# A change to a kernel

A Trainium2 kernel in Tile. Each change is traced through the code before it is run; then its result is given, and at the end why.

## The inputs

From the reference program:

~~~python
D_MODEL = 1024
BATCH = 1
SEQ = 256
DEPTH = 2
N_A_LAYERS = DEPTH // 2
N_B_LAYERS = DEPTH - N_A_LAYERS
EPS = 1e-6
PLE_DIM = 256
D_FF = ((8 * D_MODEL // 3 + 255) // 256) * 256
A_KEY_DIM = 128
A_HEADS = D_MODEL // A_KEY_DIM
A_VAL_DIM = D_MODEL // A_HEADS
A_WIDTH = A_HEADS * A_KEY_DIM
A_CHUNK = 64
B_HEADS = 16
B_NOPE = 128
B_ROPE = 64
B_VDIM = 128
B_Q_LORA = 512
B_KV_LORA = 256
Q_BLOCK = 128
ROPE_THETA = 10000.0
HEAD_DIM = 64
MOBA_HEADS = D_MODEL // (2 * HEAD_DIM)
NSA_HEADS = D_MODEL // (2 * HEAD_DIM)
NSA_KV_GROUPS = 2
NSA_HPG = NSA_HEADS // NSA_KV_GROUPS
MOBA_BLOCK = 256
MOBA_TOPK = 3
CMP_LEN = 32
CMP_STRIDE = 16
SLC_BLOCK = 64
SLC_TOPN = 16
WINDOW = 512
Q_CHUNK = 128
RMS_EPS = 1e-6
NEG = -1e9
FORCE_BONUS = 1e4
MOBA_W = MOBA_HEADS * HEAD_DIM
NSA_W = NSA_HEADS * HEAD_DIM
KV_W = NSA_KV_GROUPS * HEAD_DIM
SPLITS = [MOBA_W] * 4 + [NSA_W] + [KV_W] * 6 + [3 * NSA_HEADS] + [NSA_W]
D_IN = sum(SPLITS)
_drawn_inputs = setup_inputs
def setup_inputs(seed=0):
    out = dict(first_inputs(seed))
    for name, value in second_inputs(seed + 1).items():
        if name != "x":
            out[name + "_2"] = value
    return out
def setup_inputs(seed=0):
    import zlib
    import numpy as np
    out = dict(_drawn_inputs(seed))
    spreads = {}
    factors = {'a_out_gain': 4.461,
     'kv_norm_in': 8.0,
     'kv_latent_norm': 8.0,
     'b_q_norm': 8.0,
     'b_ada_2': 2.849,
     'pe_k_2': 8.0}
    for name, (base, spread) in spreads.items():
        noise = np.random.default_rng([zlib.crc32(name.encode()), seed]).standard_normal(out[name].shape)
        drawn = base * np.exp(spread * noise) if base else spread * noise
        out[name] = __import__('jax').numpy.asarray(drawn.astype(out[name].dtype))
    for name, factor in factors.items():
        out[name] = (out[name] * factor).astype(out[name].dtype)
    return out
~~~

## The kernel

This version passes the check below. Parts that the changes do not touch are left out, as marked.

~~~python
import math
from contextlib import ExitStack, contextmanager
import numpy as np
import concourse.bass as bass
import concourse.tile as tile
from concourse import bass_isa
from concourse import mybir
from concourse._compat import with_exitstack
F32 = mybir.dt.float32
F32R = mybir.dt.float32r
BF = mybir.dt.bfloat16
I32 = mybir.dt.int32
AF = mybir.ActivationFunctionType
OP = mybir.AluOpType
AX = mybir.AxisListType
D = 1024
FF = 2816
EPS = 1e-6
BIG = 2.0 ** 100
NEGM = -1e30
# ... lines 21 to 27 stand in the diff
    1036831949, 1033475085, 1030116802, 1026341397, 1023510243, 1019364175, 1016180025, 1012562930,
    1008981770, 1005959600, 1001931932, 998911607, 995049016, 991652109, 988353832, 984533390,
    981668463, 977573004, 974350870, 970790693, 967166816, 964208661, 960132947, 957076594]
C_DIST, C_DISTC, C_OKC, C_INVF, C_SGN, C_ID, C_MASK, C_COLS = (
    0, 384, 414, 416, 417, 418, 546, 1314)
def constants():
    c = np.zeros((128, C_COLS), np.float32)
    p = np.arange(128)
    c[:, C_ID:C_ID + 128] = np.eye(128)
    s, t = p[:, None], p[None, :]
    for i, m in enumerate((1, 2, 4, 8, 16)):
        c[:, C_MASK + 128 * i:C_MASK + 128 * (i + 1)] = (
            (s // (2 * m) == t // (2 * m)) & (s % (2 * m) < m) & (t % (2 * m) >= m))
    c[:, C_MASK + 640:C_MASK + 768] = s == t
    for m in (32, 64):
        c[:, C_MASK + 512:C_MASK + 640] += (
            (s // (2 * m) == t // (2 * m)) & (s % (2 * m) < m) & (t % (2 * m) >= m))
    q, k = p[:, None], p[None, :]
    c[:, C_DIST:C_DIST + 128] = c[:, C_DIST + 256:C_DIST + 384] = np.where(q >= k, q - k, BIG)
    c[:, C_DIST + 128:C_DIST + 256] = q + 128 - k
# ... lines 48 to 55 left out
class Step:
    __slots__ = ("load", "tok", "joint", "first", "grp")
    def __init__(self, load, tok, joint, first, grp):
        self.load, self.tok, self.joint, self.first, self.grp = load, tok, joint, first, grp
class Builder:
    def __init__(self, ctx, tc, a, stop=None):
        self.tc, self.nc, self.a, self.stop = tc, tc.nc, a, stop
        pool = lambda n, b, **k: ctx.enter_context(tc.tile_pool(name=n, bufs=b, **k))
        self.const = pool("const", 1)
        self.rawp = pool("raw", 3)
        self.whip = pool("whi", 7)
        self.wlop = pool("wlo", 7)
        self.t4p = pool("t4", 15)
        self.t2p = pool("t2", 5)
        self.h32p = pool("h32", 2)
        self.junkp = pool("junk", 1)
        self.t1p = pool("t1", 3)
        self.pp = pool("P", 4)
        self.ptp = pool("PT", 2)
        self.biasp = pool("bias", 2)
        self.smallp = pool("small", 12)
        self.miscp = pool("misc", 1)
# ... lines 78 to 84 stand in the diff
        return self.t4p.tile([128, 1024], dt, name=name, tag="t4")
    def t4v(self, k, dt=F32, name="t4"):
        return self.t4(dt, name).rearrange("p (k n) -> p k n", k=k)
    def t4hl(self, name):
        return [self.t4v(4, F32R, name) for _ in range(2)]
    def t2(self, dt=F32, name="t2"):
        return self.t2p.tile([128, 512], dt, name=name, tag="t2")
    def t1(self, dt=F32, name="t1"):
        return self.t1p.tile([128, 256], dt, name=name, tag="t1")
    def prob(self):
        return self.pp.tile([128, 416], F32, name="P", tag="P")
    def small(self, n, name="sm"):
        return self.smallp.tile([128, 16], F32, name=name, tag="sm")[:, :n]
    def acc(self):
        return self.accp.tile([128, 512], F32, name="acc", tag="acc")
    def att(self):
        return self.attp.tile([128, 512], F32, name="att", tag="att")
    def tr(self):
        return self.attp.tile([128, 512], F32, name="tr", tag="att")
    def unit(self, parts, nk, n, order=None, spare=False, pool=False):
        nc = self.nc
        raw = self.rawp.tile([128, 2048], F32, name="raw", tag="raw")[:, :nk * n].rearrange("p (k n) -> p k n", k=nk)
        for view, ap in parts:
            nc.sync.dma_start(out=view(raw), in_=ap)
        if self.then:
            self.then()
            self.then = None
        per = max(1, 1024 // n)
        out = []
        for k in range(0, nk, per):
            m = min(per, nk - k)
            hl = [p.tile([128, 1024], F32R, name=g, tag=g)[:, :m * n].rearrange("p (k n) -> p k n", k=m)
                  for p, g in (((self.t4p, "t4"),) * 2 if spare else ((self.whip, "whi"), (self.wlop, "wlo")))]
            for src, dst in order or [(lambda r: r,) * 2]:
                x = src(raw[:, k:k + m])
                nc.scalar.copy(out=dst(hl[0]), in_=x)
                (nc.gpsimd if pool else nc.vector).tensor_tensor(out=dst(hl[1]), in0=x, in1=dst(hl[0]), op=OP.subtract)
            out += [[x[:, i] for x in hl] for i in range(m)]
        return out
    def kunit(self, w, k0, nk, c0, n, **how):
        ap = w[k0 * 128:(k0 + nk) * 128, c0:c0 + n].rearrange("(k p) n -> p k n", p=128)
        return self.unit([(lambda r: r, ap)], nk, n, **how)
    @staticmethod
    def cols(w, s):
        return [x[:, s] for x in w]
    def mm3(self, out, l, r, first, last):
        self.poll()
        self.clock += 3 * (r[0].free_size() + 32)
        for i, (x, y) in enumerate(((0, 0), (0, 1), (1, 0))):
            self.nc.tensor.matmul(out, lhsT=l[x], rhs=r[y], start=first and i == 0, stop=last and i == 2)
    def mm(self, out, l, r, start=True, stop=True):
        self.clock += 4 * r.free_size() * max(l.shape[0], 64) * max(l.free_size(), 64) // 128 ** 2
        self.nc.tensor.matmul(out, lhsT=l, rhs=r, start=start, stop=stop)
    def add(self, load=None, tok=None, joint=None, first=None):
        self.steps.append(Step(load, tok, joint, first, self.grp))
    @contextmanager
    def group(self, on=True):
        self.ngrp += 1
        keep, self.grp = self.grp, self.ngrp if on else self.grp
        yield
        self.grp = keep
    def later(self, fn, age=1):
        self.dq.append([age, fn])
# ... lines 148 to 153 stand in the diff
        keep, self.inside = self.inside, True
# ... lines 155 to 164 stand in the diff
        self.dq = [[d[0] - 1, d[1]] for d in self.dq if d[0] > 0]
        for _, fn in due:
            fn()
    def weave(self, main, extra):
        keep, self.steps = self.steps, []
        main()
        ms, self.steps = self.steps, []
        extra()
        es, n = self.steps, len(ms) - 4
        self.steps = keep
        k = 0
        for i, m in enumerate(ms):
            self.steps.append(m)
            while k < len(es) and (k + 1) * n <= (i + 1) * len(es) + n // 2:
                self.steps.append(es[k])
                k += 1
    def flush(self):
        st, W, wait = self.steps, {}, []
        n = len(st)
        def load(j):
            if j < n:
                W[j] = st[j].load() if st[j].load else None
# ... lines 187 to 201 left out
        for j in range(AHEAD):
            load(j)
        for i in range(n):
            g = st[i].grp
# ... lines 206 to 209 left out
            load(i + AHEAD)
            wait.append(i)
            last = g is not None and (i + 1 == n or st[i + 1].grp != g)
            while wait and (last or len(wait) > LAG) and (last or g is None or st[wait[0]].grp != g):
# ... lines 214 to 220 left out
        self.until(lambda: not self.jobs)
# ... lines 222 to 266 left out
    def after(self, t, g, nxt):
# ... lines 268 to 274 left out
        if nxt == "final":
            if t == 0 and g == 0:
                self.fn = self.t4(name="fn")
                nc.scalar.dma_start(out=self.fn, in_=self.a["final_norm"][None, :].to_broadcast([128, D]))
            nc.vector.tensor_tensor(out=X[:, s], in0=X[:, s], in1=self.fn[:, s], op=OP.mult)
# ... lines 280 to 295 left out
        if nxt != "plain":
            xs = self.src[t] = self.t4(name="xs")
# ... lines 298 to 343 left out
    def ffn(self, l, j, nxt, r=None):
# ... lines 345 to 347 left out
        S = {} if r is None else r
# ... lines 349 to 359 left out
        for c in range(6):
            n = 512 if c < 5 else 256
            nk = 1024 // n
            for k0 in range(0, 8, nk):
                def load(c=c, k0=k0, n=n, nk=nk):
                    parts = []
                    for g in range(2):
                        ap = w1[k0 * 128:(k0 + nk) * 128, g * FF + c * 512:g * FF + c * 512 + n]
                        parts.append((lambda r, g=g: r.rearrange("p k (g n) -> p k g n", g=2)[:, :, g],
                                      ap.rearrange("(k p) n -> p k n", p=128)))
                    return self.unit(parts, nk, 2 * n)
                def tok(t, w, c=c, k0=k0, n=n, nk=nk):
                    if k0 == 0:
                        ps = [self.acc() for _ in range(2 * n // 512)]
                        S["ps", t] = ps, [ps[0][:, :n], ps[-1][:, -n:]]
                    banks, gu = S["ps", t]
                    for k in range(nk):
                        for g, ps in enumerate(banks):
                            self.mm3(ps, self.tsl(self.hT, k0 + k, t), self.cols(w[k], slice(g * 512, (g + 1) * 512)),
                                     k0 + k == 0, k0 + k == 7)
                    if k0 + nk == 8:
# ... lines 381 to 386 left out
                with self.group(c == 0 and k0 < 2 * nk):
                    self.add(load, tok, first=first if c == 0 and k0 == 0 and r is None else None)
        self.out_proj(22, lambda kp: self.kunit(w2, kp * 2, 2, 0, D), aT, self.residual(0.5, nxt))
    def residual(self, f, nxt="plain"):
        def fin(t, ps):
# ... lines 392 to 400 left out
        return fin
    def out_proj(self, nk, load, aT, fin, last=2):
        S = {}
        for kp in range(nk // 2):
            def tok(t, w, kp=kp):
                if kp == 0:
                    S[t] = [self.acc() for _ in range(2)]
                end = kp == nk // 2 - 1
                for g, k in ((0, 0), (0, 1), (1, 0), (1, 1)) if end else ((0, 0), (1, 0), (0, 1), (1, 1)):
                    self.mm3(S[t][g], aT(kp * 2 + k, t), self.cols(w[k], slice(g * 512, (g + 1) * 512)),
                                 kp == 0 and k == 0, end and k == 1)
                if end:
                    with self.tc.high_priority(offset=60):
                        fin(t, S[t])
            if kp == nk // 2 - last:
                self.ngrp += 1
            keep, self.grp = self.grp, self.ngrp if kp >= nk // 2 - last else self.grp
            self.add(lambda kp=kp: load(kp), tok)
            self.grp = keep
    def act_gemm(self, w, c0, n, fin, first=None, K=8, h=None, **how):
        S = {}
        h = h or (lambda k, t: self.tsl(self.hT, k, t))
        per = min(K, 2048 // n)
        k0 = 0
        while k0 < K:
            nk = min(per, K - k0)
            def tok(t, wt, k0=k0, nk=nk):
                if k0 == 0:
                    S[t] = self.acc()
                for k in range(nk):
                    self.mm3(S[t][:, :n], h(k0 + k, t), wt[k],
                             k0 + k == 0, k0 + k == K - 1)
                if k0 + nk == K:
                    with self.tc.high_priority(offset=60):
                        fin(t, S[t])
            self.add(lambda k0=k0, nk=nk: self.kunit(w, k0, nk, c0, n, **how), tok,
                     first=first if k0 == 0 else None)
            k0 += nk
    def ple(self, l, nxt):
        nc, a = self.nc, self.a
        S = {}
        gains = self.gcol("norm_gains", l * 32 + 24, 8)
        def load_in():
            S["p"] = self.t4(name="pt")[:, :512].rearrange("p (t n) -> p t n", t=2)
            nc.scalar.dma_start(out=S["p"], in_=a["p"][l, 0].rearrange("(t p) n -> p t n", p=128))
            S["pT"] = self.t4v(4, F32R, "pT")
            return self.kunit(a["ple_w_in"][l], 0, 2, 0, D)
# ... lines 448 to 456 left out
        def tok_in(t, w):
            S["in", t] = self.t4(name="pin")
            ps = [self.acc() for _ in range(2)]
            for g in range(2):
                s = slice(g * 512, (g + 1) * 512)
                for k in range(2):
                    self.mm3(ps[g], [x[:, k] for x in S["pT", t]], self.cols(w[k], s), k == 0, k == 1)
                nc.scalar.copy(out=S["in", t][:, s], in_=ps[g])
        def fin(g):
# ... lines 466 to 475 left out
        self.add(load_in, tok_in, first=first_in)
        with self.group():
            self.act_gemm(a["ple_w_gate"][l], 0, 512, fin(0), first=first)
            self.act_gemm(a["ple_w_gate"][l], 512, 512, fin(1), spare=True)
# ... lines 480 to 493 left out
    def hgrn(self):
        nc, a = self.nc, self.a
        w = a["a_w_in"][0]
        S = {"v": {}, "sg": {}, "fqk": {}, "og": {}}
        gains = self.gcol("norm_gains", 8, 8)
        def load_masks(_):
            mt = self.t4(name="masks")[:, :768]
# ... lines 501 to 514 left out
        def feat(hg, h2, kind):
            def joint(wt):
                if kind == "f" and h2 == 0:
                    S["fqk"][hg] = [self.t4v(4, name=n) for n in ("F", "q", "k")]
                fqk = S["fqk"][hg]
                ps = self.acc()
                for i in range(2):
                    for k in range(8):
                        self.mm3(ps[:, i * 256:(i + 1) * 256], self.cols(wt[k], slice(i * 128, (i + 1) * 128)),
                                 [x[:, k] for x in self.hT], k == 0, k == 7)
                psv = ps.rearrange("p (h n) -> p h n", h=2)
                hs = slice(2 * h2, 2 * h2 + 2)
                if kind == "q":
                    nc.scalar.activation(out=fqk[1][:, hs], in_=psv, func=AF.Copy, scale=128.0 ** -0.5)
                    return
                nc.scalar.activation(out=fqk[0][:, hs], in_=psv, func=AF.Sigmoid)
                nc.scalar.activation(out=fqk[2][:, hs], in_=psv, func=AF.Sigmoid, scale=-1.0)
                lb = self.lb
                for i in range(2):
                    h = hg * 4 + 2 * h2 + i
                    nc.vector.tensor_scalar(out=fqk[0][:, 2 * h2 + i], in0=fqk[0][:, 2 * h2 + i],
                                            scalar1=lb[:, 8 + h:9 + h], scalar2=lb[:, h:h + 1],
                                            op0=OP.mult, op1=OP.add)
                    nc.vector.tensor_scalar(out=fqk[2][:, 2 * h2 + i], in0=fqk[2][:, 2 * h2 + i],
                                            scalar1=lb[:, 8 + h:9 + h], scalar2=None, op0=OP.mult)
            return joint
        def chain(hg):
            fqk = S["fqk"][hg]
            F, A, B = (x.rearrange("p h n -> p (h n)") for x in fqk)
            accs = [self.t2(name="sT") for _ in range(2)]
# ... lines 545 to 633 left out
        for hg in range(2):
            for kind, c0 in (("f", 1024), ("q", 0)):
                for h2 in range(2):
                    self.add(lambda c=c0 + hg * 512 + h2 * 256: self.kunit(w, 0, 8, c, 256), None, feat(hg, h2, kind))
            self.add(None, None, lambda _, hg=hg: chain(hg))
            if hg == 0:
                self.add(None, None, lambda _: outs(0))
        self.act_gemm(w, 2560, 512, fin_v(1))
        self.act_gemm(w, 3584, 512, fin_g(1))
        self.add(None, None, lambda _: outs(1))
        self.out_proj(8, lambda kp: self.kunit(a["a_w_out"][0], kp * 2, 2, 0, D),
                      lambda k, t: self.tsl(S["og"][k // 4], k % 4, t), self.residual(1.0))
    def rope_tables(self):
# ... lines 647 to 656 left out
        for name, turn in (("cosT", 0.25), ("sinT", 0.0)):
# ... lines 658 to 669 left out
            tabs.append(r)
# ... lines 671 to 681 left out
    def shared_kv(self):
        nc, a, const = self.nc, self.a, self.const
        S = {}
# ... lines 685 to 693 left out
        def fin(t, ps):
# ... lines 695 to 708 left out
        with self.group():
            self.act_gemm(a["kv_w_down"], 0, 320, fin, first=first, h=lambda k, t: self.tsl(kvT[k // 4 * 4], k % 4, t))
# ... lines 711 to 729 left out
    def pT_of(self, P):
        nc = self.nc
        self.clock += 3 * 256
# ... lines 733 to 738 left out
    def mla(self):
        nc, a = self.nc, self.a
        S = {}
        gains = self.gcol("norm_gains", 32 + 8, 8)
        cqT = [x[:, 0:4] for x in self.hT]
        def make_mask(_):
            cmask = S["mask"] = self.t4(name="cmask")[:, :384]
# ... lines 746 to 756 left out
        def kv_up(g):
            def tok(t, w):
                if t == 0:
                    S["V", g] = self.t4(name="V").rearrange("p (t n) -> p t n", t=2)
# ... lines 761 to 765 left out
            def joint(w):
                KT = S["K", g] = self.t4(name="KT").rearrange("p (h n) -> p h n", h=4)
                for h2 in range(2):
                    ps = self.acc()
                    for i in range(2):
                        for k in range(2):
                            c = (2 * h2 + i) * 256
                            self.mm3(ps[:, i * 256:(i + 1) * 256], self.cols(w[k], slice(c, c + 128)),
                                     [x[:, k] for x in self.ckvT], k == 0, k == 1)
                    nc.vector.tensor_copy(out=KT[:, 2 * h2:2 * h2 + 2], in_=ps.rearrange("p (h n) -> p h n", h=2))
            return tok, joint
        def load_q(c0):
# ... lines 778 to 780 left out
            ap = a["b_w_uq"][0][:, c0:c0 + 384].rearrange("(k p) n -> p k n", p=128)
            return self.unit([(lambda r: r, ap)], 4, 384, order)
        def q_up(g, h2):
            def joint(w):
                qT = self.t2(name="qT").rearrange("p (h n) -> p h n", h=2)
                ps = self.acc()
                for i in range(2):
                    for k in range(4):
                        self.mm3(ps[:, i * 256:(i + 1) * 256], self.cols(w[k], slice(i * 128, i * 128 + 128)),
# ... lines 790 to 792 left out
                for k in range(4):
                    self.mm3(pr, self.cols(w[k], slice(256, 384)), [x[:, k] for x in cqT], k == 0, k == 3)
                qr = self.t1(name="qr")
                self.rope(pr, scale, qr)
                self.at(READY, lambda: attend(g, h2, qT, qr))
            return joint
        def attend(g, h2, qT, qr):
            KT, V = S["K", g], S["V", g]
            ps = [self.att()[:, :384] for _ in range(2)]
            rows = [slice(i * 64, (i + 1) * 64) for i in range(2)]
            for t, o, nk in ((0, 0, 128), (1, 128, 256)):
                s = slice(t * 128, (t + 1) * 128)
                for i in range(2):
                    self.mm(ps[i][:, o:o + nk], qT[:, i, s], KT[:, 2 * h2 + i, :nk], True, False)
# ... lines 807 to 811 left out
            def turn():
                PT.extend(self.pT_of(p) for p in P)
                self.at(TURNED, out)
            def out():
                po = self.att().rearrange("p (h n) -> p h n", h=2)
                for i in range(2):
                    vs = slice((2 * h2 + i) * 128, (2 * h2 + i + 1) * 128)
                    self.mm(po[:, i], V[:, 0, vs], PT[i][:, 0:256], True, False)
                    self.mm(po[:, i, 128:], V[:, 1, vs], PT[i][:, 256:384], False, True)
                if h2 == 0:
                    S["o", g] = self.t4hl("oT")
                self.split(po, [x[:, 2 * h2:2 * h2 + 2] for x in S["o", g]])
                S["done", g * 2 + h2] = True
            self.at(SOFT, turn)
        def up(g):
            tok, joint = kv_up(g)
            self.add(lambda: self.kunit(a["kv_w_up"], 0, 2, g * 1024, 1024), tok, joint)
# ... lines 829 to 833 left out
        for g in range(4):
            if g > 1:
                up(g)
            for h2 in range(2):
                self.add(lambda g=g, h2=h2: load_q(g * 768 + h2 * 384), None, q_up(g, h2))
# ... lines 839 to 841 left out
        self.out_proj(16, lambda kp: self.kunit(a["b_w_out"][0], kp * 2, 2, 0, D), oT, self.residual(1.0))
# ... lines 843 to 846 left out
    def ada(self, l):
        nc, a = self.nc, self.a
        S = {}
        w = a["w_ada_2"][l]
        def load(c, kp):
            if c == 0 and kp == 0:
                S["acc"] = {}
            if kp == 0:
                S["acc"][c] = self.t4(name="ada")
# ... lines 856 to 869 left out
        def total(c):
            tot = self.t4(name="tot")
            nc.gpsimd.partition_all_reduce(tot, S["acc"][c], 128, bass_isa.ReduceOp.add)
            if c == 2:
                GP = self.t4(name="GP")
# ... lines 875 to 886 left out
        for c in range(3):
            for kp in range(4):
                self.add(lambda c=c, kp=kp: load(c, kp), None, joint(c, kp))
            self.add(None, None, lambda _, c=c: total(c))
    def bias(self, slope):
        b = self.biasp.tile([128, 416], F32, name="bias", tag="bias")[:, :414]
        self.nc.gpsimd.tensor_scalar(out=b, in0=self.C[:, C_DIST:C_DIST + 414], scalar1=-(2.0 ** -(slope + 1)),
                                     scalar2=1.0, op0=OP.mult, op1=OP.mult)
        return b
    def scores(self, ps, q, k, more=0):
        for t, o, nk in ((0, 0, 128 + more), (1, 128 + more, 256 + more)):
            for p, x, y in zip(ps, q, k):
                self.mm(p[:, o:o + nk], x[:, t * 128:(t + 1) * 128], y[:, :nk])
    def layer2(self, l):
        nc, a = self.nc, self.a
        w, w_out = a["w_in_2"][l], a["w_out_2"][l]
        S = {}
        fm = {}
        def first(t):
            G, sh, _ = self.mod[l]
            self.norm(t, G, sh)
        def fin_vm(t, ps):
            if t == 0:
                S["vm"] = self.t4(name="vm").rearrange("p (t n) -> p t n", t=2)
            nc.vector.tensor_copy(out=S["vm"][:, t], in_=ps)
# ... lines 912 to 917 stand in the diff
                    S["vv", t] = self.acc()
                for k in range(nk):
                    self.mm3(S["vv", t][:, :304].rearrange("p (b n) -> p b n", b=2), self.tsl(self.hT, k0 + k, t),
                             [bass.AP(tensor=x.tensor, offset=x[:, 128:].offset, ap=[list(x.ap[0]), [256, 2], [1, 152]])
                              for x in wt[k]], k0 + k == 0, k0 + k == 7)
                if k0 == 6:
                    vv = S["v", t] = self.t2(name="vsw")
                    nc.vector.tensor_copy(out=vv[:, :304], in_=S["vv", t][:, :304])
                    gt = S["gt", t] = self.miscp.tile([128, 24], F32, name="gates", tag=f"gates{t}")
                    nc.scalar.activation(out=gt, in_=S["vv", t][:, 280:304], func=AF.Sigmoid)
            def joint(wt, k0=k0, nk=nk):
                if k0 == 0:
                    S["kk"] = [self.att() for _ in range(2)]
                for k in range(nk):
                    for i in range(2):
# ... lines 933 to 945 stand in the diff
                for k in range(8):
                    self.mm3(ps[:, i * 256:(i + 1) * 256], self.cols(wt[k], slice(i * 128, (i + 1) * 128)),
                             [x[:, k] for x in self.hT], k == 0, k == 7)
            return ps.rearrange("p (h n) -> p h n", h=2)
        def pair_unit(c0):
            parts, order = [], []
            for g in range(2):
                parts.append((lambda r, g=g: r[:, :, g * 128:(g + 1) * 128],
                              w[:, c0 + g * 256:c0 + g * 256 + 128].rearrange("(k p) n -> p k n", p=128)))
                order.append((lambda r, g=g: r[:, :, g * 128:(g + 1) * 128].rearrange("p k (i n) -> p k i n", i=2),
                              lambda r, g=g: r.rearrange("p k (i g n) -> p k i g n", g=2, i=2)[:, :, :, g]))
            return self.unit(parts, 8, 256, order)
        def load_cmp():
            S["w1"] = []
            w2 = S["w2"] = self.miscp.tile([128, 128], F32, name="w2", tag="w2")
            for b, (n1, n2) in enumerate((("w_ck1_2", "w_ck2_2"), ("w_cv1_2", "w_cv2_2"))):
                w1 = self.t4(name="w1").rearrange("p (j n) -> p j n", j=16)
                nc.scalar.dma_start(out=w1, in_=a[n1][l].rearrange("(j p) n -> p j n", p=128))
# ... lines 964 to 969 stand in the diff
            wins = []
            for b, pe in enumerate(("pe_k_2", "pe_v_2")):
                KD = self.t4(name="KD")[:, :514].rearrange("p (g n) -> p g n", g=2)
                for g in range(2):
                    src = ps[g * 64:(g + 1) * 64, b]
                    nc.scalar.copy(out=KD[0:64, g, 1:257], in_=src)
                    nc.scalar.copy(out=KD[64:128, g, 0:256], in_=src)
                kv = KD[:, :, 1:257].rearrange("p g (i j two) -> p g i j two", i=16, two=2)[:, :, :, :, 0]
                W = self.t2(name="win").rearrange("p (a j g i) -> p a j g i", a=2, j=8, g=2)
                for h in range(2):
                    for g in range(2):
                        nc.vector.tensor_tensor(
                            out=W[:, h, :, g].rearrange("p j i -> p i j"), in0=kv[:, g],
                            in1=self.gcol(pe, l * 16 + 8 * h, 8)[:, None, :].to_broadcast([128, 16, 8]), op=OP.add)
                wins.append(W)
            self.at(WINS, lambda: hidden(wins))
        rows = [slice(b * 64, (b + 1) * 64) for b in range(2)]
        def hidden(wins):
            pp = self.tr()[:, :30]
# ... lines 989 to 992 left out
                            j == 0, j == 15)
            u, z = [self.miscp.tile([128, 30], F32, name=n, tag=n) for n in ("gu", "gz")]
            nc.vector.tensor_copy(out=u, in_=pp)
            nc.vector.tensor_tensor(out=z, in0=u, in1=u, op=OP.mult)
            nc.vector.tensor_scalar(out=z, in0=z, scalar1=0.044715, scalar2=1.0, op0=OP.mult, op1=OP.add)
            nc.vector.tensor_tensor(out=z, in0=z, in1=u, op=OP.mult)
            nc.scalar.activation(out=z, in_=z, func=AF.Tanh, scale=math.sqrt(2.0 / math.pi))
            nc.vector.tensor_scalar(out=z, in0=z, scalar1=1.0, scalar2=0.5, op0=OP.add, op1=OP.mult)
            nc.vector.tensor_tensor(out=z, in0=z, in1=u, op=OP.mult)
            self.at(TURNED, lambda: keys_of(z))
        def keys_of(z):
            pc = self.tr()
            w2 = S["w2"]
            self.mm(pc[:, :30], w2[0:64], z[0:64])
            for g, r in enumerate(rows):
                nc.vector.tensor_copy(out=S["keys"][0][r, :15], in_=pc[r, g * 15:(g + 1) * 15])
            pv = self.tr()
            for g in range(2):
                self.mm(pv[:15, g * 64:(g + 1) * 64], z[64:128, g * 15:(g + 1) * 15], w2[64:128, 0:64])
# ... lines 1012 to 1024 stand in the diff
        def ev_k(o, ps):
            nc.vector.tensor_copy(out=o, in_=ps)
        def ev_z(o, ps):
            nc.scalar.activation(out=o, in_=ps, func=AF.Silu)
        def put_y(k, po, z):
            if k % 4 == 0:
                S["y", k // 4] = self.t4hl("yT")
            y = self.t1(name="y32")
            nc.vector.tensor_tensor(out=y, in0=po, in1=z, op=OP.mult)
            self.split(y, [x[:, k % 4] for x in S["y", k // 4]])
            S["done", k] = True
        def moba(i):
            self.until(lambda: ("turned", 7 if i < 2 else i - 2) in S)
            q, k = fm["qm"], fm["km"]
            PT = []
            ps = [self.att()[:, :384] for _ in rows]
            self.scores(ps, [q[r, i] for r in rows], [k[r, i] for r in rows])
            with self.tc.high_priority(offset=AHEAD_OF):
                P = [self.softmax(ps[h], self.bias(2 * i + h)) for h in range(2)]
            vs = [slice((2 * i + h) * 64, (2 * i + h + 1) * 64) for h in range(2)]
            def turn():
                PT.extend(self.pT_of(p) for p in P)
# ... lines 1047 to 1052 stand in the diff
                for h, r in enumerate(rows):
                    self.mm(po[r, 128:], S["vm"][:, 1, vs[h]], PT[h][:, 256:384], False, True)
                put_y(i, po, fm["zm"][:, i])
            self.at(SOFT, turn)
        def nsa(i):
            self.until(lambda: "cmp" in S and (i == 0 or ("turned", 3 + i) in S))
            q = fm["qn"]
            vc = S["cmp"]
            bias = [self.bias(4 * g + i) for g in range(2)]
            rs, ri = [[self.small(6, n) for _ in rows] for n in ("rs6", "ri6")]
            Ps = [[self.prob() for _ in range(2)] for _ in rows]
            Pcs = [P[0][:, 384:414].rearrange("p (t n) -> p t n", t=2) for P in Ps]
            for b in range(2):
                ps = [self.att() for _ in rows]
                more = 15 * (b == 0)
                self.scores(ps, [q[r, i] for r in rows], [S["keys"][b][r] for r in rows], more)
                with self.tc.high_priority(offset=AHEAD_OF):
                    if b == 0:
                        for g in range(2):
                            mx = self.small(2, "mxc")
# ... lines 1073 to 1084 left out
                    nc.vector.tensor_tensor(out=ri[g][:, 4:6], in0=ri[g][:, 4:6], in1=self.C[:, C_OKC:C_OKC + 2],
                                            op=OP.mult)
                    rv = ri[g].rearrange("p (b t) -> p b t", t=2)
                    for t in range(2):
                        gt = S["gt", t][:, (4 * g + i) * 3:(4 * g + i) * 3 + 3]
                        nc.vector.tensor_tensor(out=rv[:, 0:2, t], in0=rv[:, 0:2, t], in1=gt[:, 1:3], op=OP.mult)
                        nc.vector.tensor_tensor(out=rv[:, 2:3, t], in0=rv[:, 2:3, t], in1=gt[:, 0:1], op=OP.mult)
                    for b in range(2):
                        self.scaled(Ps[g][b], ri[g][:, 2 * b:2 * b + 2])
                    nc.vector.tensor_tensor(out=Pcs[g], in0=Pcs[g], in1=ri[g][:, 4:6, None].to_broadcast([128, 2, 15]),
                                            op=OP.mult)
            O = {}
            def turn(b):
                O[b] = [self.pT_of(Ps[g][b]) for g in range(2)]
                if b == 0:
                    pt = self.tr()[:15].rearrange("p (g n) -> p g n", g=2)
                    for g in range(2):
                        for t in range(2):
                            nc.tensor.transpose(pt[:, g, t * 128:(t + 1) * 128], Pcs[g][:, t], self.idt)
                    O["c"] = self.t2(name="PTc").rearrange("p (g n) -> p g n", g=2)[:15]
# ... lines 1105 to 1110 stand in the diff
                vs = [slice(b * 152 + g * 64, b * 152 + (g + 1) * 64) for g in range(2)]
                for g, r in enumerate(rows):
                    self.mm(po[r], S["v", 0][:, vs[g]], PT[g][:, 0:256], b == 0, False)
                for g, r in enumerate(rows):
                    self.mm(po[r, 128:], S["v", 1][:, vs[g]], PT[g][:, 256:384], False, False)
                if b == 0:
                    turn(1)
                    S["turned", 4 + i] = True
                    return
                for g, r in enumerate(rows):
# ... lines 1121 to 1135 stand in the diff
                for g in range(2):
                    o = 512 + g * 256 + kp * 128
                    parts.append((lambda r, g=g: r[g * 64:(g + 1) * 64], w_out[o:o + 128].rearrange("(k p) n -> p k n", p=64)))
                return self.unit(parts, 2, D)
            return self.kunit(w_out, kp * 2 - 4, 2, 0, D, spare=True)
        def fin(t, ps):
            ss, z = self.small(2, "ssy"), []
            for g in range(2):
                junk = self.junkp.tile([128, 512], BF, name="junk", tag="junk")
                nc.scalar.activation(out=junk, in_=ps[g], func=AF.Square, scale=D ** -0.5, accum_out=ss[:, g:g + 1])
                z.append(self.t2(name="z"))
                nc.vector.tensor_tensor(out=z[g], in0=ps[g], in1=self.mod[l][2][:, g * 512:(g + 1) * 512], op=OP.mult)
            r = self.rsqrt((ss[:, 0:1], ss[:, 1:2]))
            for g in range(2):
                X = self.X[t][:, g * 512:(g + 1) * 512]
                nc.vector.scalar_tensor_tensor(out=X, in0=z[g], scalar=r, in1=X, op0=OP.mult, op1=OP.add)
                self.after(t, g, "out" if l else "pre")
# ... lines 1153 to 1159 stand in the diff
    b.out = out
    nc = tc.nc
    def done(name):
        if stop != name:
            return False
        b.flush()
        for t in range(2 if stop != "b1" else 0):
            nc.sync.dma_start(out=out[0, t * 128:(t + 1) * 128], in_=b.X[t])
        return True
    late = lambda f: (lambda: b.add(None, None, lambda _: f()))
    b.weave(lambda: b.ffn(0, 0, "pre"), lambda: [late(f)() for f in (b.setup_rest, b.lower_bounds)])
    if done("ffn00"):
        return
    b.hgrn()
    if done("mix0"):
        return
    b.weave(lambda: b.ffn(0, 1, "plain"), late(b.rope_tables))
    if done("ffn01"):
        return
# ... lines 1179 to 1182 left out
    b.add(None, None, lambda _: b.ada_start())
# ... lines 1184 to 1217 left out
~~~

## The check

Each version is built for the chip and then run in the instruction-level simulator with its race detector on. The run must end, and the outputs must be finite and agree with the reference within bounds. A version can fail by a data race, a semaphore race, a deadlock, NaN or inf, wrong values, a read of memory that it has not written, or a refusal by the build. The simulator fills memory that was never written with NaN and refuses most reads of bytes that still belong to an earlier tile. Tile gives a tile its slot at its first write; tiles of one tag take their slots in the order in which the code first writes them, while other ready work may be reordered; a deadlock over slots is found when the kernel is built. The race detector takes semaphore waits and drains, with what follows from them, as order. Queue order serves between TensorE's matmuls and transposes, except in the row-tile case below; on another engine it does not order a compute instruction's write after an earlier compute instruction's read, whatever the distance. It also counts as data races, when nothing orders them, two engines on one PSUM bank and 32-partition quadrant, reads included; two matmuls from different row tiles of one tiling mode into one bank and quadrant; and two Pool instructions in which different Q7 cores both read or both write the same 16 partitions, the cores being counted from each operand's start partition. A wait on an engine's compute instruction covers its earlier compute instructions. Most reads of SBUF or PSUM bytes last written under another tensor's name are refused, padding included.

## Change 1, to the kernel above

~~~diff
--- before.py
+++ after.py
@@ -21,7 +21,7 @@
 LAG = 1
 AHEAD = 2
 HPT = 60
-READY, SOFT, TURNED, WINS, SPACE = 9600, 16000, 4000, 20000, 19000
+READY, SOFT, TURNED, WINS, NSA, MOBA = 9600, 16000, 4000, 20000, 26000, 14000
 AHEAD_OF = 150
 INV_FREQ = [
     1065353216, 1061157137, 1058010522, 1054337179, 1050798235, 1047712803, 1043732615, 1040747895,
@@ -78,7 +78,7 @@
         self.modp = pool("mod", 2)
         self.accp, self.attp = [pool(n, 4, space=bass.MemoryType.PSUM) for n in ("acc", "att")]
         self.steps, self.grp, self.ngrp, self.dq = [], None, 0, []
-        self.clock, self.jobs, self.njobs, self.inside = 0, [], 0, False
+        self.clock, self.pace, self.jobs, self.njobs, self.inside, self.held = 0, 0, [], 0, False, []
         self.ss, self.r, self.src = {}, {}, {}
         self.setup()
     def t4(self, dt=F32, name="t4"):
@@ -148,6 +148,10 @@
     def at(self, cols, fn):
         self.njobs += 1
         self.jobs.append((self.clock + cols, self.njobs, fn))
+    def paced(self, cols, space, fn):
+        t = max(cols, self.pace - self.clock)
+        self.at(t, fn)
+        self.pace = self.clock + t + space
     def run_job(self):
         job = min(self.jobs, key=lambda j: j[:2])
         self.jobs.remove(job)
@@ -155,10 +159,17 @@
         job[2]()
         self.inside = keep
     def poll(self):
+        if not self.inside:
+            due = [f for c, f in self.held if c()]
+            self.held = [h for h in self.held if not h[0]()]
+            for f in due:
+                self.at(0, f)
         while not self.inside and self.jobs and min(j[0] for j in self.jobs) <= self.clock:
             self.run_job()
     def until(self, done):
         while not done():
+            if not self.jobs:
+                self.poll()
             self.run_job()
     def event(self):
         due = [d for d in self.dq if d[0] <= 0]
@@ -912,6 +923,8 @@
         self.ngrp += 1
         self.grp = self.ngrp
         self.act_gemm(w, 1024, 512, fin_vm, first=first)
+        self.grp = None
+        self.add(lambda: load_cmp(), None, lambda wt: cmp(wt))
         for k0, nk in ((0, 3), (3, 3), (6, 2)):
             def tok(t, wt, k0=k0, nk=nk):
                 if k0 == 0:
@@ -933,13 +946,9 @@
                         self.mm3(S["kk"][i][:, :256], self.cols(wt[k], slice(i * 256, i * 256 + 128)),
                                  [x[:, k0 + k] for x in self.hT], k0 + k == 0, k0 + k == 7)
                 if k0 == 6:
-                    keys = self.t4(name="keys")
-                    S["keys"] = keys[:, :271], keys[:, 512:768]
                     for i in range(2):
                         nc.scalar.copy(out=S["keys"][i][:, -256:], in_=S["kk"][i][:, :256])
             self.add(lambda k0=k0, nk=nk: self.kunit(w, k0, nk, 2816, 536), tok, joint)
-            if k0 == 0:
-                self.grp = None
         def two(wt):
             ps = self.acc()
             for i in range(2):
@@ -964,6 +973,8 @@
                 S["w1"].append(w1)
                 for i in range(2):
                     nc.scalar.dma_start(out=w2[b * 64:(b + 1) * 64, i * 64:(i + 1) * 64], in_=a[n2][l])
+            keys = self.t4(name="keys")
+            S["keys"] = keys[:, :271], keys[:, 512:768]
             return self.kunit(w, 0, 8, 2560, 256)
         def cmp(wt):
             ps = two(wt)
@@ -1012,13 +1023,13 @@
             vc = self.miscp.tile([16, 128], F32, name="vcmp", tag="vcmp")
             nc.vector.tensor_copy(out=vc[:15], in_=pv[:15, :128])
             S["cmp"] = vc
-        self.add(load_cmp, None, cmp)
         def feat(name, h2, fn):
             def joint(wt):
                 ps = two(wt)
                 if h2 == 0:
                     fm[name] = self.t4v(4, name=name)
                 fn(fm[name][:, 2 * h2:2 * h2 + 2], ps)
+                S[name, h2] = True
             return joint
         def ev_q(o, ps):
             nc.scalar.activation(out=o, in_=ps, func=AF.Copy, scale=0.125)
@@ -1047,6 +1058,9 @@
                 S["turned", i] = True
                 self.at(TURNED, out)
             def out():
+                if ("zm", i // 2) not in S:
+                    self.held.append((lambda: ("zm", i // 2) in S, out))
+                    return
                 po = self.att()[:, :256]
                 for h, r in enumerate(rows):
                     self.mm(po[r], S["vm"][:, 0, vs[h]], PT[h][:, 0:256], True, False)
@@ -1105,6 +1119,9 @@
                     nc.scalar.copy(out=O["c"], in_=pt)
                 self.at(TURNED, lambda: out(b))
             def out(b):
+                if b and ("zn", i // 2) not in S:
+                    self.held.append((lambda: ("zn", i // 2) in S, lambda: out(b)))
+                    return
                 if b == 0:
                     O["po"] = self.att()[:, :256]
                 po, PT = O["po"], O[b]
@@ -1121,15 +1138,29 @@
                     self.mm(po[r], vc[:15, r], O["c"][:, g], False, True)
                 put_y(4 + i, po, fm["zn"][:, i])
             self.at(2 * SOFT, lambda: turn(0))
-        for h2 in range(2):
-            for nm, c0, ev in (("qn", 2048, ev_q), ("zn", 3352, ev_z)):
-                self.add(lambda c=c0 + h2 * 128: pair_unit(c), None, feat(nm, h2, ev))
-            self.add(None, None, lambda _, h2=h2: [self.at(READY + i * SPACE, lambda i=i: nsa(2 * h2 + i)) for i in range(2)])
-        for h2 in range(2):
-            for nm, c0, ev in (("qm", 0, ev_q), ("km", 512, ev_k), ("zm", 1536, ev_z)):
-                self.add(lambda c=c0 + h2 * 256: self.kunit(w, 0, 8, c, 256), None, feat(nm, h2, ev))
-            self.add(None, None, lambda _, h2=h2: [self.at(READY + i * SPACE // 2, lambda i=i: moba(2 * h2 + i))
-                                                   for i in range(2)])
+        def unit(nm, h2):
+            c0, ev = dict(qn=(2048, ev_q), zn=(3352, ev_z), qm=(0, ev_q), km=(512, ev_k), zm=(1536, ev_z))[nm]
+            if nm[1] == "n":
+                load = lambda: pair_unit(c0 + h2 * 128)
+            else:
+                load = lambda: self.kunit(w, 0, 8, c0 + h2 * 256, 256)
+            self.add(load, None, feat(nm, h2, ev))
+        def attentions(fn, h2, space):
+            self.add(None, None, lambda _: [self.paced(READY, space, lambda i=i: fn(2 * h2 + i)) for i in range(2)])
+        unit("qn", 0)
+        attentions(nsa, 0, NSA)
+        unit("qn", 1)
+        attentions(nsa, 1, NSA)
+        unit("zn", 0)
+        unit("qm", 0)
+        unit("km", 0)
+        attentions(moba, 0, MOBA)
+        unit("zn", 1)
+        unit("zm", 0)
+        unit("qm", 1)
+        unit("km", 1)
+        attentions(moba, 1, MOBA)
+        unit("zm", 1)
         def load_out(kp):
             if kp < 2:
                 parts = []
@@ -1153,7 +1184,7 @@
         def yT(k, t):
             self.until(lambda: ("done", (k + 4) % 8) in S)
             return self.tsl(S["y", 1 - k // 4], k % 4, t)
-        self.out_proj(8, load_out, yT, fin, 4)
+        self.out_proj(8, load_out, yT, fin, 3)
 @with_exitstack
 def kernel_body(ctx, tc, a, out, stop=None):
     b = Builder(ctx, tc, a, stop)
~~~

### Trace

1. The hunks in order:
   - Constants: `SPACE` becomes `NSA, MOBA`.
   - Builder state: `pace` and `held` are added. They exist only in Python.
   - Queue: `paced` is new, `poll` releases held jobs, and `until` polls when `jobs` is empty.
   - `layer2`: the compression step moves ahead of the three 536-column units, and `self.grp = None` moves with it.
   - `keys` (tag t4) is now created in `load_cmp`, not in the `k0 == 6` joint.
   - `feat` records `S[name, h2]`.
   - The `out` of `moba` and of `nsa` may park itself in `held` until its gate (`zm` or `zn`) exists.
   - The unit order is rewritten as qn0, qn1, zn0, qm0, km0, zn1, zm0, qm1, km1, zm1.
   - `out_proj(..., 4)` becomes 3.

2. Names and closures. `load_cmp`, `cmp` and `two` are defined after the `add` that uses them, but they sit in lambdas run by `flush`. The local `unit` does not hide `self.unit`. `attentions` binds `i=i`, and `fn` and `h2` are per call. `SPACE` has no remaining printed use. Closed.

3. Does anything read `keys` before it is written? `keys[:, :271]` has columns 0..14 written by `keys_of` for both row halves, and 15..270 written by `S["keys"][i][:, -256:]`. `keys[:, 512:768]` is written whole. `scores` with `more` = 15 reads y[:, :143] and y[:, :271]; with 0 it reads up to 256 of the second view. `nsa` waits for `"cmp" in S`, set at the end of `keys_of`, and its first job is queued after qn0, which follows the `k0 == 6` joint. All bytes have writers under the name `keys`. Columns 271..511 are not read. Closed.

4. Can `keys_of` now run before the `k0 == 6` copies, and does it find `S["keys"]`? One 3-k unit advances the clock by 2·3·3·336 = 6048 in tok and 6·3·288 = 5184 in joint, about 11.2k. `hidden` is due 20000 after `cmp`, so it falls in the second unit, and `keys_of` about 4000 later. `S["keys"]` was set at load, so the name exists. The two writers touch disjoint columns of one tile, and Tile orders what overlaps.

5. PSUM during that overlap. `S["kk"]` holds two of four att slots across all three units. `pp` takes a third and `pc` a fourth; `pv` needs another. `pp` is released by `tensor_copy(out=u, in_=pp)`, on which `z` and therefore `keys_of` depend. So `pv` gets pp's slot without waiting for kk. Each tile has its own bank, so interleaving with open kk and vv groups disturbs no `has_written` bits; the Trainium skill's PSUM page limits a clear to the bank and quadrants written. The matmuls on z[0:64] and z[64:128] use different row tiles but go to `pc` and `pv`, two banks. No collision.

6. acc slots: vv holds two through the 536-column units, and `cmp` takes one and releases it through the KD copies. Four suffice.

7. Does `cmp` see both halves of `hT`? It is ungrouped and follows the grouped vm steps, and the printed loop drains a group at `last`. Both `first(t)` calls belong to the first vm step. The lines of `flush` that run tok and joint are left out, but the other joints rely on the same sequence. No fault visible.

8. t2 (5 slots): two `win` tiles live until `hidden`, and the two `vsw` tiles are written at k0 = 6. Then two vsw plus one or two `PTc`. It fits.

9. Now the job queue. Can `until` meet an empty queue? In `until`, `poll` may release a held job with `at(0, f)` and run it at once, after which `run_job` takes `min` of an empty list. That path needs an empty queue with an unreleased holder outside a job. Every `mm3` polls first, so holders are released at the first `mm3` after their gate is set. The first `yT` call precedes a poll, but asks only for `("done", 4)`, due far earlier (step 10). Later `yT` calls come after polls. The path is not reached on these numbers.

10. Clock trace from the end of qn0, taken as 0: one unit costs 16·864 = 13824. nsa jobs are due at 9.6k, 35.6k, 61.6k and 87.6k; moba0 at 113.6k and moba1 at 127.6k. An nsa spends 32000 + 4000 + 4000 to reach `out(1)`: about 50k for i = 0, when zn0 (two units, about 28k plus jobs) exists. nsa2 reaches it near 102k, and zn1 ends near 69k plus jobs. moba0's `out` comes near 134k, and zm0 is the sixth unit, about 83k plus jobs. So these holds rarely trigger.

11. moba2 and moba3: each nsa adds about 9.8k of clock, so km1 ends near 150k, past `pace` = 141.6k. Then moba2 is due near 160k and its `out` near 180k, while zm1 ends near 172k. If `out` is nevertheless held, zm1's flag and the next `mm3` release it.

12. Nested waits: moba0 waits for `("turned", 7)`, set in nsa3's `out(0)`, before any hold, since `if b and` skips b = 0. Running jobs by time, nsa3's turn and `out(0)` precede moba1. moba2 waits for `("turned", 0)`, set in a turn before any hold. No wait depends on a held job. Closed.

13. Could put_y(5) come before put_y(4), leaving `S["y", 1]` missing? Both share a gate, and their outs are about 26000 apart (less for moba), while polls come every 864. The window is tiny and not hit by step 10.

14. P and PT: `nsa(i)` waits for turned 3+i, set after `turn(0)` and `turn(1)` have read all four P tiles. PT has two slots, so a long hold would make a later turn's PT copy wait. The held matmuls need only their gate and an att slot, and ready work may be reordered, so that is a stall.

15. t4 (15 slots) at the end: vm, qm, km, zm, four y, two GP and eight spare weight tiles make 18 at worst, when kp = 3 loads before moba3's scores. Those over the 15 wait for qm, km, vm or zm, released by moba3's scores and `out`, which need no new t4 tile. The y tiles are first written before. Earlier, vm, keys, two w1 and two KD are few. With last = 3 the group is kp 1..3: whi and wlo hold two each, t4 eight. No cycle found.

16. Forecast: no access lacks a writer, order is Tile's, and arithmetic is unchanged. The riskiest new access is `keys_of` writing `keys` amid the kk accumulation, closed by creating `keys` in `load_cmp` and by the disjoint columns. Remaining risk lies in slot deadlock and the left-out scheduler lines. It is expected to pass.

Verdict before the run: it passes the check (chance of passing: 77 in 100).

### Result

The version passed the check. It also gave the right result on a Trainium2 chip.

## Why change 1 passed

A near version read memory that it had not written, or went out of bounds:

~~~text
RuntimeError: Attempt to read data for sbuf tensor zn_10365 (id: 1623) accessed memory that's potentially conflicting with
  - t4_9506 (line 116, id: 1499)
~~~

From that version to this one:

~~~diff
--- before.py
+++ after.py
@@ -79,5 +79,5 @@
         self.accp, self.attp = [pool(n, 4, space=bass.MemoryType.PSUM) for n in ("acc", "att")]
         self.steps, self.grp, self.ngrp, self.dq = [], None, 0, []
-        self.clock, self.pace, self.jobs, self.njobs, self.inside = 0, 0, [], 0, False
+        self.clock, self.pace, self.jobs, self.njobs, self.inside, self.held = 0, 0, [], 0, False, []
         self.ss, self.r, self.src = {}, {}, {}
         self.setup()
@@ -160,8 +160,15 @@
         self.inside = keep
     def poll(self):
+        if not self.inside:
+            due = [f for c, f in self.held if c()]
+            self.held = [h for h in self.held if not h[0]()]
+            for f in due:
+                self.at(0, f)
         while not self.inside and self.jobs and min(j[0] for j in self.jobs) <= self.clock:
             self.run_job()
     def until(self, done):
         while not done():
+            if not self.jobs:
+                self.poll()
             self.run_job()
     def event(self):
@@ -1023,4 +1030,5 @@
                     fm[name] = self.t4v(4, name=name)
                 fn(fm[name][:, 2 * h2:2 * h2 + 2], ps)
+                S[name, h2] = True
             return joint
         def ev_q(o, ps):
@@ -1051,4 +1059,7 @@
                 self.at(TURNED, out)
             def out():
+                if ("zm", i // 2) not in S:
+                    self.held.append((lambda: ("zm", i // 2) in S, out))
+                    return
                 po = self.att()[:, :256]
                 for h, r in enumerate(rows):
@@ -1109,4 +1120,7 @@
                 self.at(TURNED, lambda: out(b))
             def out(b):
+                if b and ("zn", i // 2) not in S:
+                    self.held.append((lambda: ("zn", i // 2) in S, lambda: out(b)))
+                    return
                 if b == 0:
                     O["po"] = self.att()[:, :256]
~~~

The easiest place to break is `put_y(4 + i, po, fm["zn"][:, i])` for i = 2. `zn` is one t4 tile written in halves, and `unit("zn", 1)` now follows `attentions(nsa, 1, NSA)`.

Clock from the end of qn0: nsa3, due at 87.6k, runs `self.until(...)` for `("turned", 6)`. That forces nsa2's `turn(0)`, `out(0)` and `turn(1)` early, at 1536 columns each. Its `out(1)` falls due near 96.2k. The zn1 unit, delayed by the columns of these jobs, ends near 99.8k, so a `poll` inside that unit reaches `out(1)` before the second half of `zn` exists.

`if b and ("zn", i // 2) not in S:` parks it. `S[name, h2] = True` follows the write, and `poll` then re-queues it.

The near version lacks those lines. Its message, a read of `zn` conflicting with an earlier `t4` tile, fits a read of the unwritten half; it does not name the instruction, so nsa2 is the likely reader. The deciding rule comes from the check and the message: most reads of bytes last written under another tensor's name are refused. The clock figures are hand counts, not run.

The trace in hindsight. The forecast was right, but the decisive risk was dismissed.

Step 10 is false. "nsa2 reaches it near 102k" leaves out the `until` in nsa3: recounted, `out(1)` is due near 96.2k. "zn1 ends near 69k plus jobs" leaves the jobs unadded: the end is near 99.8k. "So these holds rarely trigger" is therefore wrong: on this count the nsa hold is taken for i = 2, and the near version's run shows the read it prevents. "About 50k for i = 0" is near 44.2k, still after zn0. Step 10's "near 134k" and the figures of step 11 are short as well: step 11 adds the columns of the nsa jobs but not those of moba0 and moba1. Recounted, moba0's `out` comes near 142k, km1 ends near 159k, moba2 is due near 169k and zm1 ends near 181k, so the moba holds are still not taken. Step 16 calls `keys_of` the riskiest new access, but the near version failed on `zn`.

Step 9's release at every `mm3` and step 12's absence of a wait on a held job are what made the hold safe. Step 7 rested on left-out lines of `flush`, and step 14's stall was a guess. The pass settles the slot-deadlock doubts of steps 14 and 15 for the build.

To carry over. When a reordering puts a tile's writer after jobs queued by a clock, recount each job's due time with every forced `until` run and every job's own columns added. Then check that a gate set after the write covers each half that the job reads.
